# A change to a kernel

A Trainium2 kernel in raw Bass. Each change is traced through the code before it is run; then its result is given, and at the end why.

## The inputs

From the reference program:

~~~python
D_MODEL = 1024
BATCH = 1
SEQ = 128
DEPTH = 2
DEC_BATCH = 1
DEC_SEQ = 256
PAST_LEN = 128
F32 = jnp.float32
GRID_W = 64
BLOCK = 128
ROPE_BASE = 10000.0
NEG = -1e30
LN_EPS = 1e-5
RMS_EPS = 1e-6
HY_W = 256
HY_BANDS = 16
HY_EMB = 1 + 2 * HY_BANDS
HY_FFN = 64
HY_SIN_FREQ = 1.0
HY_FAST_DECAY = 0.3
HY_SLOW_DECAY = 1.5
HY_TARGET = 1e-2
WIN_HEADS = 4
WIN_KV_HEADS = 2
WIN_HD = 64
WINDOW = 128
RET_HEADS = 4
RET_DK = 64
RET_DV = 128
MLA_HEADS = 4
MLA_Q_LORA = 256
MLA_KV_LORA = 128
MLA_NOPE = 64
MLA_ROPE = 32
MLA_V = 64
N_EXPERTS = 16
N_GROUPS = 4
TOP_K = 2
D_EXPERT = 256
ROUTE_SCALE = 2.5
N_BRANCH = 4
ALPHA = (2.0 * DEPTH) ** 0.25
BETA = (8.0 * DEPTH) ** -0.25
COL_SIZES = (3 * HY_W,
             WIN_HEADS * WIN_HD, WIN_KV_HEADS * WIN_HD, WIN_KV_HEADS * WIN_HD,
             RET_HEADS * RET_DK, RET_HEADS * RET_DK, RET_HEADS * RET_DV, RET_HEADS * RET_DV,
             MLA_Q_LORA, MLA_KV_LORA, MLA_ROPE,
             N_BRANCH * D_MODEL)
~~~

The reference program's inputs, by name, type and shape:

~~~text
x_prompt: float32 [1, 128, 1024]
x_sample: float32 [1, 256, 1024]
cache_win_k: float32 [1, 2, 128, 2, 64]
cache_win_v: float32 [1, 2, 128, 2, 64]
cache_mla_ckv: float32 [1, 2, 128, 128]
cache_mla_krope: float32 [1, 2, 128, 32]
state_ret_fwd: float32 [1, 2, 4, 64, 128]
state_ret_bwd: float32 [1, 2, 4, 64, 128]
c: float32 [1, 1024]
c_ctx: float32 [1024]
w_ada: float32 [2, 1024, 6144]
b_ada: float32 [2, 6144]
w_in: float32 [2, 1024, 7328]
hy_conv_w: float32 [2, 3, 768]
hy_conv_b: float32 [2, 768]
hy_w1: float32 [2, 33, 64]
hy_b1: float32 [2, 64]
hy_w2: float32 [2, 64, 64]
hy_b2: float32 [2, 64]
hy_w3: float32 [2, 64, 1024]
hy_bias: float32 [2, 2, 256]
win_sink: float32 [2, 4]
ret_decay_fwd: float32 [2, 4]
ret_decay_bwd: float32 [2, 4]
mla_q_norm: float32 [2, 256]
mla_kv_norm: float32 [2, 128]
mla_w_uq: float32 [2, 256, 384]
mla_w_ukv: float32 [2, 128, 512]
w_br_a: float32 [2, 256, 1024]
w_br_b: float32 [2, 256, 1024]
w_br_c: float32 [2, 512, 1024]
w_br_d: float32 [2, 256, 1024]
w_out: float32 [2, 1024, 1024]
ln1_g: float32 [2, 1024]
ln1_b: float32 [2, 1024]
ln2_g: float32 [2, 1024]
ln2_b: float32 [2, 1024]
router_w: float32 [1024, 16]
router_b: float32 [16]
moe_w_gate: float32 [2, 16, 1024, 256]
moe_w_up: float32 [2, 16, 1024, 256]
moe_w_down: float32 [2, 16, 256, 1024]
~~~

## The kernel

This version passes the check below. Parts that the changes do not touch are left out, as marked.

~~~python
import math
from contextlib import ExitStack
import numpy as np
import concourse.bass as bass
from concourse import mybir
F32 = mybir.dt.float32
F32R = mybir.dt.float32r
BF16 = mybir.dt.bfloat16
ALU = mybir.AluOpType
ACT = mybir.ActivationFunctionType
AX = mybir.AxisListType
P = 128
D = 1024
DT = D // P
DEPTH = 2
LP, LS = 128, 256
TOK = LP + LS
NT = TOK // P
GRID_W = 64
SEG = ((0, LP), (LP, TOK))
HYC = 256
BANDS, HY_FFN = 16, 64
HY_EMB = 1 + 2 * BANDS
HEADS = 4
WIN_HD = 64
NOPE, ROPE, MV = 64, 32, 64
QK = NOPE + ROPE
DV = 128
N_EXPERTS, N_GROUPS, D_EXPERT = 16, 4, 256
EPG = N_EXPERTS // N_GROUPS
ROUTE_SCALE = 2.5
ALPHA = (2.0 * DEPTH) ** 0.25
LN_EPS, RMS_EPS = 1e-5, 1e-6
NEG = -1e30
TWO_PI_A = 6.28125
TWO_PI_B = 2.0 * math.pi - TWO_PI_A
ROUND = 1.5 * 2.0 ** 23
PI_BELOW = 3.1415925
SLOTS = 6
MIX_SLOTS = 4
SPLIT_SLOTS = 3
OUT_HELD = 4
BANKS = 8
ADA_UNITS = 4
ADA_BLOCKS = 6 * D // (ADA_UNITS * P)
ADA_FIRST = 2 * D // (ADA_UNITS * P)
FT = 3
GROUP = 32
GROUPS = P // GROUP
def reader(unit):
    if unit.startswith("ada"):
        n = int(unit[3:])
        return f"a{n // ADA_UNITS}" if n % ADA_UNITS == ADA_UNITS - 1 else None
    if unit.startswith("out"):
        return f"out{NT - 1}1" if unit == f"out{DT - 1}" else None
    if unit.startswith("br"):
        return unit[:3] + "3"
    if unit[:2] in ("rv", "rg", "cq", "ck"):
        n = int(unit[2])
        return None if n % 2 == 0 else unit[:2] + (str(n // 2) if unit[0] == "r" else "") + str(NT - 1)
    if unit == "krope":
        return "krp"
    if unit[0] == "g" and unit[1:].isdigit():
        return "gate" + unit[1:]
    return unit
def gate(d, b):
    return (f"gate{d}{b}", [f"g{d}{b}"], [f"gate{d}{b}"])
def ada(n):
    return (f"a{n}", [f"ada{ADA_UNITS * n + i}" for i in range(ADA_UNITS)], [f"a{n}"])
def mod(n):
    return (f"m{n}", [], [f"m{n}"])
def stages():
    s = [ada(0), ada(1), ada(2), ada(3), mod(0), mod(1), mod(2), mod(3),
         ("hT", [], [f"hT{d}" for d in range(DT)]),
         ("fil1", [], ["fil1"]),
         ("hy", [f"hy{i}" for i in range(6)], [f"hy{i}" for i in range(6)]),
         ("fil2", [], ["fil2"]),
         ("rk", ["rk0", "rk1"], ["rk0", "rk1"]),
         ("rq", ["rq0", "rq1"], ["rq0", "rq1"]),
         ("fil3", [], [f"fil3{t}{o}" for t in range(FT) for o in range(2)]),
         ("vT", [], [f"vT{t}" for t in range(NT)]),
         ("rv0", ["rv0", "rv1"], [f"rv0{t}" for t in range(NT)]),
# ... lines 83 to 87 left out
         ("rg1", ["rg2", "rg3"], [f"rg1{t}" for t in range(NT)]),
         ("uT", [], [f"uT{t}" for t in range(NT)]),
         ("wq", ["wq0", "wq1"], ["wq0", "wq1"]),
         ("wk", ["wk"], ["wk"]),
         ("U1", [], [f"U1{f}" for f in range(FT)])]
    for h in range(HEADS):
        s += [(f"ra{h}", [], [f"ra{h}a", f"ra{h}b"])]
        s += [gate(0, h)]
        s += [(f"ro{h}", [], [f"ro{h}"])]
    s += [("yu", [], ["yu0", "yu1"]),
          ("kr", [], ["kr"]),
          ("qkrot", [], ["pq", "pk"]),
          ("kBo", [], ["kBo"]),
          ada(4),
          ("cq", ["cq0", "cq1"], [f"cq{t}" for t in range(NT)]),
          mod(4),
          ("ck", ["ck0", "ck1"], [f"ck{t}" for t in range(NT)]),
          ("krp", ["krope"], ["krp"]),
          ("rs", [], ["rsf", "rsb"])]
    for t in range(NT):
        s += [(f"sB{t}", [], [f"sB{t}{h}" for h in range(HEADS)])]
        if t == 1:
            s += [("dT", [], ["cqT0", "cqT1", "ckT", "krO"])]
        s += [[gate(1, 0)], [gate(1, 1), gate(1, 2)], [gate(1, 3), gate(2, 0)]][t] + [ada(5 + t)]
        s += [(f"pB{t}", [], [f"pB{t}{h}" for h in range(HEADS)]), mod(5 + t), (f"oB{t}", [], [f"oB{t}"])]
    s += [("qD", [], [f"qD{h}" for h in range(HEADS)]),
          ("rK", [], ["rK"]),
          ("kD", [], [f"kD{h}" for h in range(HEADS)]),
          ("vD", [], ["vD0", "vD1"]),
          ("rD", [], ["rD0", "rD1"]),
          ada(8), mod(8)]
    for t in range(NT):
        s += [(f"sD{t}", [], [f"sD{t}{h}" for h in range(HEADS)])]
        s += [[gate(2, 1), gate(2, 2)], [gate(2, 3), gate(3, 0)], [gate(3, 1), gate(3, 2)]][t] + [ada(9 + t)]
        s += [(f"pD{t}", [], [f"pD{t}{h}" for h in range(HEADS)]), mod(9 + t), (f"oD{t}", [], [f"oD{t}"])]
    s += [gate(3, 3),
          ("ycT", [], [f"ycT{k}" for k in range(4)]),
          ]
    for d in range(DT):
        if d >= 4:
            s += [gate(d, b) for b in range(4)]
        s += [(f"br{d}", [f"br{d}a", f"br{d}b"], [f"br{d}{b}" for b in range(4)])]
    s += [("g1", [], [f"g1{c}{h}" for c in range(2) for h in range(2)]),
          ("out", [f"out{k}" for k in range(DT)], [f"out{t}{h}" for t in range(NT) for h in range(2)]),
          ("g2", [], [f"g2{c}{h}" for c in range(2) for h in range(2)]),
          ("h2T", [], [f"h2T{d}" for d in range(DT)]),
          ("rt", [], ["rt"]),
# ... lines 135 to 137 left out
UNITS = [u for _, us, _ in stages() for u in us]
JOBS = [j for _, _, js in stages() for j in js]
UNIT_AT = {u: i for i, u in enumerate(UNITS)}
UNITS_BEFORE = [len(UNITS[s::MIX_SLOTS]) if s < MIX_SLOTS else 0 for s in range(SLOTS)]
UNITS_LAYER = [n + N_EXPERTS for n in UNITS_BEFORE]
MOE_SLOT = [(MIX_SLOTS + j) % SLOTS for j in range(SLOTS)]
IN_UNITS = ([f"hy{i}" for i in range(6)] + ["rk0", "rk1", "rq0", "rq1"] + [f"rv{i}" for i in range(4)]
            + [f"rg{i}" for i in range(4)] + ["wq0", "wq1", "wk", "cq0", "cq1", "ck0", "ck1", "krope"]
            + [f"g{d}{b}" for d in range(DT) for b in range(4)])
SPLIT_UNITS = [u for u in UNITS if u in IN_UNITS]
HALF_UNITS = [u for u in SPLIT_UNITS if reader(u) is None]
ITEMS = [i for n, us, _ in stages() if us for i in ([n] if n[0] == "a" else us)]
SPLIT_AHEAD = {ITEMS[i - 1]: u for i, u in enumerate(ITEMS) if u in SPLIT_UNITS and i and u != SPLIT_UNITS[0]}
SUM_JOBS = [f"sum{t}{h}" for t in range(NT) for h in range(2)]
JOB_AT = {j: i for i, j in enumerate(JOBS)}
JOBS_BEFORE = [len(JOBS[b::BANKS]) for b in range(BANKS)]
assert JOB_AT["cbT"] % BANKS > 1
GATE_BANK, UP_BANK, SUM_BANK = 0, 1, 2
JOBS_LAYER = [n + (2 * N_EXPERTS if b < SUM_BANK else 1) for b, n in enumerate(JOBS_BEFORE)]
JOB_AT |= {j: BANKS * JOBS_BEFORE[SUM_BANK + n] + SUM_BANK + n for n, j in enumerate(SUM_JOBS)}
PARTS = [("conv_w", 18), ("conv_b", 6), ("hy_bias", 4), ("hy_b1", 1), ("hy_b2", 1), ("hy_w1", HY_FFN),
         ("hy_w2", HY_FFN), ("decay", 12), ("q_norm", 2), ("b_ada", 48), ("sink", HEADS), ("kv_norm", 128),
         ("s0f", 2 * DV), ("s0b", 2 * DV), ("ctx_k", LP), ("ctx_v", 2 * WIN_HD), ("ctx_ckv", LP), ("ctx_kr", LP),
         ("w_uq", 2 * HEADS * QK), ("w_ukv", HEADS * (NOPE + MV))]
PART_AT = {}
_at = 0
for _n, _w in PARTS:
    PART_AT[_n] = (_at, _w)
    _at += _w
N_PARAM = _at
CONSTS = [("fwd_s", 2 * 2 * LS), ("fwd_p", 2 * LP), ("inv_s", 2 * 2 * LS), ("inv_p", 2 * LP), ("zT", TOK),
# ... lines 169 to 171 left out
CONST_AT = {}
_at = 0
for _n, _w in CONSTS:
    CONST_AT[_n] = (_at, _w)
    _at += _w
N_CONST = _at
def shape_constants():
    c = {}
    def dft(L):
        w = np.pi * (np.arange(L) + 0.5) / L
        a = np.arange(L)[:, None] * w[None, :]
        return np.cos(a), np.sin(a)
    def by_tile(a):
        return a.reshape(-1, P, a.shape[1]).transpose(1, 0, 2)
# ... lines 186 to 205 left out
    def swap(n, half):
        m = np.zeros((n, n))
        for i in range(n):
            j = i + half if (i // half) % 2 == 0 else i - half
            m[j, i] = 1.0
        return m
    def rope(rot):
        nf = rot // 4
        inv = np.float32(10000.0) ** (-np.arange(nf, dtype=np.float32) / nf)
        row = np.repeat(np.arange(LS // GRID_W, dtype=np.float32), GRID_W)
        col = np.tile(np.arange(GRID_W, dtype=np.float32), LS // GRID_W)
        ang = np.concatenate([row[:, None] * inv, col[:, None] * inv], -1)
        co, si = np.cos(ang).T, np.sin(ang).T
        return np.concatenate([co, co], 0), np.concatenate([-si, si], 0)
# ... lines 220 to 224 left out
    c["cos_b"], c["sin_b"] = np.tile(cb, (2, 1)), np.tile(sb, (2, 1))
# ... lines 226 to 237 left out
    for n, w in (("row_sel", 2), ("expert_sel", N_EXPERTS)):
        c[n] = np.tile(np.eye(GROUP)[:, :w], (GROUPS, 1))
    block = np.concatenate([np.asarray(c[n], np.float32).reshape(P, w) for n, w in CONSTS], 1)
# ... lines 241 to 243 left out
def build(nc, x_in, cond, units_ada, units_in, units_br, units_out, units_moe, params, hy_w3, ln_rows, router_w,
          router_b, consts, dist, hy_decay, y_prompt, y_sample, new_k, new_v, new_ckv, new_krope, new_rf, new_rb):
    x_dram = nc.dram_tensor("x_of_layer", [P, NT, D], F32, kind="Internal").ap()
    comb_dram = nc.dram_tensor("combine_rows", [N_EXPERTS, TOK], F32, kind="Internal").ap()
    with ExitStack() as ctx:
        def sb(name, shape):
            return ctx.enter_context(nc.sbuf_tensor(name, shape, F32))
        def raw_sem(name):
            return ctx.enter_context(nc.semaphore(name))
        psum = ctx.enter_context(nc.psum_tensor("psum", [P, BANKS, 512], F32))
# ... lines 254 to 256 left out
        X = sb("X", [P, NT, D])
        hT_at = nc.sbuf_base
        sb("hT", [P, DT, TOK])
# ... lines 260 to 267 left out
        R1 = sb("R1", [P, 10752])
        GR = sb("GR", [P, 6144])
        RE = sb("RE", [P, 3328])
# ... lines 271 to 293 left out
        def split(name, *shape):
            t = nc.alloc_sbuf_tensor_at(name, [P, *shape], F32R, offset=split_at[0])
            split_at[0] += 4 * int(np.prod(shape))
            assert split_at[0] <= mixers_end
            return t
# ... lines 299 to 307 left out
        def region(t, at, *shape):
            n = int(np.prod(shape))
            v = t[:, at:at + n]
            if len(shape) == 2:
                return v.rearrange("p (a b) -> p a b", a=shape[0])
            if len(shape) == 3:
                return v.rearrange("p (a b c) -> p a b c", a=shape[0], b=shape[1])
            return v
        def part(name):
            a, w = PART_AT[name]
            return prm[:, a:a + w]
        def const(name):
            a, w = CONST_AT[name]
            return cst[:, a:a + w]
        Kc, Ks = region(R1, 0, FT, 512), region(R1, 1536, FT, 512)
        zc = region(R1, 3072, 6, TOK)
        U = region(R1, 5376, FT, 2, HYC)
# ... lines 325 to 334 left out
        qD = region(R1, 2784, HEADS, TOK)
        kD = region(R1, 4320, HEADS, 512)
# ... lines 337 to 351 left out
        E = region(RE, 0, HEADS, 4, P)
        AT = region(RE, 2048, 2, 640)
        dst = region(RE, 2048, 6, P)
        S = region(RE, 0, HEADS, TOK)
        PT = region(RE, 1536, HEADS, TOK)
# ... lines 357 to 360 left out
        ycT = rv[:, :, :].rearrange("p a b -> p (a b)")[:, 0:4 * TOK].rearrange("p (a b) -> p a b", a=4)
        ident = const("ident")
        uq = part("w_uq").rearrange("p (a b) -> p a b", a=2)
        ukv = part("w_ukv").rearrange("p (a b) -> p a b", a=HEADS)
        comb = region(R1, 7680, NT, N_EXPERTS)
        combT = region(R1, 7680 + 64, TOK)
        scores = region(R1, 7680 + 512, NT * N_GROUPS, EPG)
        kout = region(R1, 9216, P)
        fc = region(RE, TOK, TOK)
        sqj = region(RE, 2048, 256)
        upd = region(RE, 0, 2, 512)
        mod_rows = ([region(R1, 512 * n, 512) for n in range(ADA_FIRST)]
                    + [region(R1, 9472 + 512 * (n % 2), 512) for n in range(ADA_FIRST, ADA_BLOCKS)])
        rows = region(R1, 7680 + 1024, 640)
        rt_rows = region(R1, 9472, TOK)
        comb_rows = comb_dram.rearrange("(a b) (c n) -> a b c n", b=2, c=1)
        slot_loaded = [raw_sem(f"slot_loaded{s}") for s in range(SLOTS)]
        layer_free = raw_sem("layer_free")
        filled = [raw_sem(f"bank_filled{b}") for b in range(BANKS)]
        drained = [raw_sem(f"bank_drained{b}") for b in range(BANKS)]
        zeros = ctx.enter_context(nc.sbuf_tensor("zeros", [P, 512], BF16))
        per_layer = {}
        def sem(name, increments):
            s = raw_sem(name)
            per_layer[name] = increments
            return s
        def nth(l, s, k):
            return l * per_layer[s.name] + k
# ... lines 389 to 465 left out
        def settle(eng):
            eng.sem_inc(settled, 1)
        def bank(job):
            return JOB_AT[job] % BANKS
        def filling(l, job):
            return l * JOBS_LAYER[bank(job)] + JOB_AT[job] // BANKS + 2
        def draining(l, job):
            return l * JOBS_LAYER[bank(job)] + JOB_AT[job] // BANKS + 1
        def slot_of(unit):
            return UNIT_AT[unit] % MIX_SLOTS
        def loading(l, unit):
            s = slot_of(unit)
            return l * (16 * UNITS_LAYER[s]) + 16 * (UNIT_AT[unit] // MIX_SLOTS + 1)
        def wait_read(eng, l, u):
            if (job := reader(u)) is not None:
                eng.wait_ge(filled[bank(job)], filling(l, job))
                psum[:, bank(job), :]
            elif u.startswith("ada"):
                n = int(u[3:])
                eng.wait_ge(ada_used, nth(l, ada_used, (ADA_UNITS - 1) * (n // ADA_UNITS) + n % ADA_UNITS + 1))
            elif u in HALF_UNITS:
                eng.wait_ge(half_used, nth(l, half_used, HALF_UNITS.index(u) + 1))
            else:
                eng.wait_ge(out_used, nth(l, out_used, int(u[3:]) + 1))
        block = ctx.enter_context(nc.Block())
        @block.sync
        def _(sp):
# ... lines 493 to 497 left out
            def source(l, u):
                if u.startswith("ada"):
                    return units_ada[l, int(u[3:])]
                if u.startswith("br"):
                    return units_br[l, 2 * int(u[2]) + "ab".index(u[3])]
                if u.startswith("out"):
                    return units_out[l, int(u[3:])]
                return units_in[l, IN_UNITS.index(u)]
            def slot(s):
                return ring[:, s, :, :].rearrange("p a b -> p (a b)")
            with sp.Fori(0, DEPTH) as l:
                for i, u in enumerate(UNITS):
                    s = i % MIX_SLOTS
                    if i >= MIX_SLOTS:
                        wait_read(sp, l, UNITS[i - MIX_SLOTS])
                    else:
                        sp.wait_ge(w_lo_ready, nth(l, w_lo_ready, MOE_SLOT.index(s) + 1))
# ... lines 515 to 534 left out
        def _(pe):
# ... lines 536 to 581 left out
            def turn_rows(job, parts):
                pe.wait_ge(drained[bank(job)], draining(l, job))
                o = psum[:, bank(job), :]
                at = 0
                for a in parts:
                    n, m = a.shape[0], a.shape[1]
                    i = nc.tensor.transpose(o[0:m, at:at + n], a, ident[0:n, 0:n])
                    at += n
                i.then_inc(filled[bank(job)], 1)
            def do_gate(d, b):
                project(f"g{d}{b}", f"gate{d}{b}")
# ... lines 593 to 633 left out
            def modulation_columns(n):
                pe.wait_ge(mod_rows_ready, nth(l, mod_rows_ready, n + 1))
                pe.wait_ge(drained[bank(f"m{n}")], draining(l, f"m{n}"))
                o = psum[:, bank(f"m{n}"), :]
                for j in range(ADA_UNITS):
                    i = mm(o[:, 2 * j:2 * j + 2], mod_rows[n][:, j * P:(j + 1) * P], const("row_sel"),
                           start=True, stop=True)
                i.then_inc(filled[bank(f"m{n}")], 1)
            def rows_of(job, col, ready):
                pe.wait_ge(mod_ready, nth(l, mod_ready, ready))
                for c in range(2):
                    for h in range(2):
                        pe.wait_ge(drained[bank(f"{job}{c}{h}")], draining(l, f"{job}{c}{h}"))
                        o = psum[:, bank(f"{job}{c}{h}"), :]
                        for d in range(4):
                            i = mm(o[:, d * P:(d + 1) * P],
                                   modT[:, col + 4 * h + d, c:c + 1].to_broadcast([P, P]), ident, start=True, stop=True)
                        i.then_inc(filled[bank(f"{job}{c}{h}")], 1)
# ... lines 652 to 668 left out
            def attend_turn(n, t):
                pe.wait_ge(prob_ready, nth(l, prob_ready, (0 if n == "B" else 3) + t + 1))
                for h in range(HEADS):
                    turn_rows(f"p{n}{t}{h}", [S[:, h, c * P:(c + 1) * P] for c in range(1 if t == 0 else 3)])
# ... lines 673 to 692 left out
            for name, us, js in stages():
# ... lines 694 to 777 left out
                elif name.startswith("ro"):
# ... lines 779 to 784 left out
                    A = AT[:, h % 2, :]
# ... lines 786 to 827 left out
                elif name == "qD":
                    pe.wait_ge(dT_ready, nth(l, dT_ready, 3))
                    for h in range(HEADS):
                        pe.wait_ge(drained[bank(f"qD{h}")], draining(l, f"qD{h}"))
                        o = psum[:, bank(f"qD{h}"), :]
                        for k in range(2):
                            i = mm(o[0:QK, 0:TOK], uq[:, k, h * QK:(h + 1) * QK], cqT[:, k, :],
                                   start=k == 0, stop=k == 1)
                        i.then_inc(filled[bank(f"qD{h}")], 1)
                elif name == "rK":
                    pe.wait_ge(krr_ready, nth(l, krr_ready, 1))
# ... lines 839 to 843 left out
                elif name == "kD":
                    for h in range(HEADS):
                        pe.wait_ge(drained[bank(f"kD{h}")], draining(l, f"kD{h}"))
                        o = psum[:, bank(f"kD{h}"), :]
                        w = ukv[:, h, 0:NOPE]
                        mm(o[0:NOPE, 0:TOK], w, ckvT, start=True, stop=True)
                        mm(o[0:NOPE, TOK:512], w, part("ctx_ckv"), start=True, stop=True).then_inc(filled[bank(f"kD{h}")], 1)
                elif name == "vD":
                    for x in range(2):
# ... lines 853 to 859 left out
                elif name == "rD":
                    pe.wait_ge(qD_ready, nth(l, qD_ready, 4))
                    for x in range(2):
                        pe.wait_ge(drained[bank(f"rD{x}")], draining(l, f"rD{x}"))
                        o = psum[:, bank(f"rD{x}"), :]
                        settle(pe)
                        for y in range(2):
                            i = mm(o[NOPE:QK, y * LS:(y + 1) * LS], const("perm_d")[NOPE:QK, :],
                                   qD[NOPE:QK, 2 * x + y, LP:TOK], start=True, stop=True)
                        i.then_inc(filled[bank(f"rD{x}")], 1)
                elif name[:2] in ("sB", "sD"):
                    n, t = name[1], int(name[2])
# ... lines 872 to 903 left out
                    for b, n in enumerate((2, 2, 4, 2)):
                        pe.wait_ge(drained[bank(f"br{d}{b}")], draining(l, f"br{d}{b}"))
                        o = psum[:, bank(f"br{d}{b}"), :]
                        for k in range(n):
                            w = (wa if at < 5 else wb)[:, at % 5, :]
                            i = mm(o[:, 0:TOK], w, src[at], start=k == 0, stop=k == n - 1)
                            at += 1
                        i.then_inc(filled[bank(f"br{d}{b}")], 1)
                elif name == "g1":
                    rows_of("g1", 16, 6)
                elif name == "g2":
                    rows_of("g2", 40, ADA_BLOCKS)
                elif name == "out":
                    pe.wait_ge(merged_ready, nth(l, merged_ready, 8))
                    for j in js:
                        pe.wait_ge(drained[bank(j)], draining(l, j))
                        psum[:, bank(j), :]
                    def out_product(k, t):
                        w = ring[:, slot_of(f"out{k}"), :, :].rearrange("p a b -> p (a b)")
                        for h in range(2):
                            i = mm(psum[:, bank(js[2 * t + h]), :], merged[:, k, t * P:(t + 1) * P],
                                   w[:, h * 512:(h + 1) * 512], start=k == 0, stop=k == DT - 1,
                                   skip_group_check=True)
                            if k == DT - 1:
                                i.then_inc(filled[bank(js[2 * t + h])], 1)
                        if k < DT - 1 and t == NT - 1:
                            i.then_inc(out_used, 1)
# ... lines 931 to 977 left out
            def down_tile(f, t):
                hi, lo = w_hi[:, (4 + f) % SPLIT_SLOTS, :], w_lo[:, (4 + f) % SPLIT_SLOTS, :]
                a_hi, a_lo = hid_hi[:, f, t * P:(t + 1) * P], hid_lo[:, f, t * P:(t + 1) * P]
                for h in range(2):
                    o, c = psum[:, SUM_BANK + 2 * t + h, :], slice(h * 512, (h + 1) * 512)
                    mm(o, a_hi, hi[:, c], start=False, stop=False, skip_group_check=True)
                    mm(o, a_hi, lo[:, c], start=False, stop=False, skip_group_check=True)
                    i = mm(o, a_lo, hi[:, c], start=False, stop=False, skip_group_check=True)
                return i
            def down(e, f):
                pe.wait_ge(w_lo_ready, l * (6 * N_EXPERTS) + e * 6 + SLOTS + 4 + f + 1)
                pe.wait_ge(hid_ready, l * 32 + e * 2 + f + 1)
                for t in range(NT):
                    i = down_tile(f, t)
                i.then_inc(down_used, 1)
            def close_tile(t):
                for b in (SUM_BANK + 2 * t, SUM_BANK + 2 * t + 1):
                    mm(psum[:, b, :], zeros[:, 0:P], zeros[:, :], start=False, stop=True,
                       skip_group_check=True).then_inc(filled[b], 1)
# ... lines 997 to 1028 left out
        def _(pool):
# ... lines 1030 to 1033 left out
            def product_s(order):
                pool.wait_ge(U_ready, nth(l, U_ready, 3 * order + 3))
                pool.wait_ge(K_ready, nth(l, K_ready, 6))
                if order == 1:
                    pool.wait_ge(filled[bank("yv1")], filling(l, "yv1"))
                    psum[:, bank("yv1"), :]
                o = slice(order * HYC, (order + 1) * HYC)
                nc.gpsimd.tensor_tensor(Ys, U[:, :, 0, :], Ks[:, :, o], ALU.mult)
                nc.gpsimd.tensor_tensor(hyB, U[:, :, 1, :], Kc[:, :, o], ALU.mult)
                pool.drain()
                nc.gpsimd.tensor_tensor(Ys, Ys, hyB, ALU.add).then_inc(Ys_ready, 1)
# ... lines 1045 to 1050 left out
            for name, us, js in stages():
# ... lines 1052 to 1070 left out
                elif name == "dT":
# ... lines 1072 to 1076 left out
                    pool.dma_start(new_krope[l], dtok[:, 0, 384:416]).then_inc(outs_stored, 16)
            wait_read(pool, l, SPLIT_UNITS[-1])
            pool.wait_ge(x_stored, nth(l, x_stored, 16))
            settle(pool)
# ... lines 1081 to 1098 left out
        def _(act):
            F = nc.scalar.activation
# ... lines 1101 to 1105 left out
            def rsqrt(a, b, value):
                act.wait_ge(var_ready, value)
                F(rstd[:, a:b], mv[:, a:b, 1], ACT.Ln)
                act.drain()
                return F(rstd[:, a:b], rstd[:, a:b], ACT.Exp, scale=-0.5)
            def next_var():
                var_turn[0] += 1
                return nth(l, var_ready, var_turn[0])
            def plain_norm(xn, t, value):
                rsqrt(NT + t, NT + t + 1, value)
                act.drain()
                F(nmean[:, t, 1:2], nmean[:, t, 0:1], ACT.Identity, scale=rstd[:, NT + t:NT + t + 1])
                act.drain()
                F(xn[:, t, :], X[:, t, :], ACT.Identity, scale=rstd[:, NT + t:NT + t + 1], bias=nmean[:, t, 1:2])
            def norms(xn):
                rsqrt(0, 1, next_var()).then_inc(rstd_ready, 1)
                rsqrt(1, 2, next_var()).then_inc(rstd_ready, 1)
                plain_norm(xn, 0, next_var())
                rsqrt(2, 3, next_var()).then_inc(rstd_ready, 1)
                plain_norm(xn, 1, next_var())
                plain_norm(xn, 2, next_var())
                act.drain().then_inc(xn_ready, 1)
            def take_gate(d, b):
                if d >= 4:
                    act.wait_ge(merged_ready, nth(l, merged_ready, d - 3))
                act.wait_ge(filled[bank(f"gate{d}{b}")], filling(l, f"gate{d}{b}"))
                F(gates[:, 4 * (d % 4) + b, :], psum[:, bank(f"gate{d}{b}"), 0:TOK], ACT.Sigmoid).then_inc(drained[bank(f"gate{d}{b}")], 1)
                act.drain().then_inc(gate_ready, 1)
            def high_part(e, j, layer_first=False):
                s = MOE_SLOT[j]
                act.wait_ge(slot_loaded[s], l * (16 * UNITS_LAYER[s]) + e * 16 + 16 * (UNITS_BEFORE[s] + 1))
                if layer_first:
                    pass
                elif j in (1, 2):
                    act.wait_ge(down_used, l * 32 + e * 2 + j)
                else:
                    b, n = {0: (UP_BANK, 0), 3: (GATE_BANK, 1), 4: (UP_BANK, 1), 5: (GATE_BANK, 2)}[j]
                    act.wait_ge(filled[b], l * JOBS_LAYER[b] + e * 2 + JOBS_BEFORE[b] + n + 1)
                F(w_hi[:, j % SPLIT_SLOTS, :], ring[:, s, :, :].rearrange("p a b -> p (a b)"), ACT.Copy)
                act.drain().then_inc(w_hi_ready, 1)
            def silu_gate(e, f):
                b = GATE_BANK
                act.wait_ge(filled[b], l * JOBS_LAYER[b] + e * 2 + JOBS_BEFORE[b] + f + 2)
                F(sg[:, f, :], psum[:, b, 0:TOK], ACT.Silu).then_inc(drained[b], 1)
                act.drain().then_inc(silu_ready, 1)
# ... lines 1151 to 1153 left out
            l = layer.enter_context(act.Fori(0, DEPTH))
            def high_of_unit(u):
                n = SPLIT_UNITS.index(u)
                act.wait_ge(slot_loaded[slot_of(u)], loading(l, u))
                if n >= 2:
                    wait_read(act, l, SPLIT_UNITS[n - 2])
                F(u_hi[:, n % 2, :], ring[:, slot_of(u), :, :].rearrange("p a b -> p (a b)"), ACT.Copy)
                act.drain().then_inc(u_hi_ready, 1)
            for name, us, js in stages():
                if name == "hT":
                    high_of_unit(SPLIT_UNITS[0])
                for item in [name] if name[0] == "a" else us:
                    if item in SPLIT_AHEAD:
                        high_of_unit(SPLIT_AHEAD[item])
                if name[0] == "a":
                    n = int(name[1:])
                    if n in (ADA_FIRST, ADA_FIRST + 1):
                        act.wait_ge(Yc_ready, nth(l, Yc_ready, 2))
                        act.wait_ge(Ys_ready, nth(l, Ys_ready, 2))
                    elif n > ADA_FIRST:
                        act.wait_ge(filled[bank(f"m{n - 2}")], filling(l, f"m{n - 2}"))
                        psum[:, bank(f"m{n - 2}"), :]
                    act.wait_ge(filled[bank(name)], filling(l, name))
                    F(mod_rows[n], psum[:, bank(name), :], ACT.Copy).then_inc(drained[bank(name)], 1)
                    act.drain().then_inc(mod_rows_ready, 1)
                elif name in ("hT", "h2T"):
                    act.wait_ge(mod_ready, nth(l, mod_ready, ADA_FIRST if name == "hT" else ADA_BLOCKS))
                    s, sc = (0, 8) if name == "hT" else (24, 32)
                    for d in range(1, DT, 2):
                        act.wait_ge(filled[bank(js[d])], filling(l, js[d]))
                        o = psum[:, bank(js[d]), :]
                        h = h32 if name == "hT" else h2
                        for c, (a, b) in enumerate(SEG):
# ... lines 1187 to 1189 left out
                        act.drain().then_inc(hT_odd, 1)
                        act.wait_ge(hT_even, nth(l, hT_even, (0 if name == "hT" else 4) + d // 2 + 1))
                        for dd in (d - 1, d):
                            F(x_hi[:, dd, :], h[:, dd, :], ACT.Copy)
# ... lines 1194 to 1199 left out
                elif name == "K":
                    for j in js:
                        f = int(j[2])
                        act.wait_ge(x_split, nth(l, x_split, DT))
                        act.wait_ge(filled[bank(j)], filling(l, j))
                        F((Kc if j[1] == "c" else Ks)[:, f, :], psum[:, bank(j), :], ACT.Copy).then_inc(drained[bank(j)], 1)
                        act.drain().then_inc(K_ready, 1)
                elif name == "vT":
# ... lines 1208 to 1223 left out
                elif name == "rk":
                    for j in range(2):
                        act.wait_ge(filled[bank(f"rk{j}")], filling(l, f"rk{j}"))
                        F(rk[:, j, :], psum[:, bank(f"rk{j}"), 0:TOK], ACT.Copy, scale=64.0 ** -0.5).then_inc(drained[bank(f"rk{j}")], 1)
                        act.drain().then_inc(rk_ready, 1)
                elif name == "rq":
                    for j in range(2):
                        act.wait_ge(filled[bank(f"rq{j}")], filling(l, f"rq{j}"))
                        F(rq[:, j, :], psum[:, bank(f"rq{j}"), 0:TOK], ACT.Copy).then_inc(drained[bank(f"rq{j}")], 1)
                        act.drain().then_inc(rq_ready, 1)
                elif name in ("rv0", "rv1"):
# ... lines 1235 to 1237 left out
                    for t in range(NT):
                        act.wait_ge(filled[bank(f"{name}{t}")], filling(l, f"{name}{t}"))
                        F(rv[:, t, c:c + 256], psum[:, bank(f"{name}{t}"), 0:256], ACT.Copy).then_inc(drained[bank(f"{name}{t}")], 1)
                        act.drain().then_inc(rv_ready, 1)
                elif name in ("rg0", "rg1"):
# ... lines 1243 to 1247 left out
                elif name in ("U0", "U1"):
                    for f in range(FT):
# ... lines 1250 to 1252 left out
                        act.wait_ge(filled[bank(f"{name}{f}")], filling(l, f"{name}{f}"))
                        F(U[:, f, :, :].rearrange("p a b -> p (a b)"), psum[:, bank(f"{name}{f}"), :], ACT.Copy).then_inc(drained[bank(f"{name}{f}")], 1)
                        act.drain().then_inc(U_ready, 1)
                elif name == "wq":
                    for j in range(2):
                        act.wait_ge(filled[bank(f"wq{j}")], filling(l, f"wq{j}"))
                        F(qB[:, j, :], psum[:, bank(f"wq{j}"), 0:TOK], ACT.Copy).then_inc(drained[bank(f"wq{j}")], 1)
                        act.drain().then_inc(qB_raw, 1)
                elif name == "wk":
                    act.wait_ge(filled[bank("wk")], filling(l, "wk"))
                    F(kB[:], psum[:, bank("wk"), 0:TOK], ACT.Copy).then_inc(drained[bank("wk")], 1)
                    act.drain().then_inc(kB_raw, 1)
                elif name.startswith("gate"):
# ... lines 1266 to 1268 left out
                elif name == "rs":
                    for x in range(2):
                        act.wait_ge(filled[bank(js[x])], filling(l, js[x]))
                        F(st_out[:, x, :], psum[:, bank(js[x]), :][0:64, :], ACT.Copy).then_inc(drained[bank(js[x])], 1)
                        act.drain().then_inc(st_ready, 1)
                    act.wait_ge(dtok_raw, nth(l, dtok_raw, 3))
# ... lines 1275 to 1294 left out
                elif name[:2] in ("pB", "pD"):
                    n = P if name[2] == "0" else TOK
                    for h in (1, 3):
                        act.wait_ge(filled[bank(js[h])], filling(l, js[h]))
                        F(PT[:, h, 0:n], psum[:, bank(js[h]), :][:, 0:n], ACT.Copy).then_inc(drained[bank(js[h])], 1)
                        act.drain().then_inc(PT_ready, 1)
                elif name == "dT":
# ... lines 1302 to 1305 left out
                    act.wait_ge(filled[bank("ckT")], filling(l, "ckT"))
                    F(ckvT, psum[:, bank("ckT"), 0:TOK], ACT.Copy).then_inc(drained[bank("ckT")], 1)
                    act.drain().then_inc(dT_ready, 1)
                elif name == "qD":
                    for h in range(HEADS):
                        act.wait_ge(filled[bank(js[h])], filling(l, js[h]))
                        F(qD[0:QK, h, :], psum[:, bank(js[h]), :][0:QK, 0:TOK], ACT.Copy).then_inc(drained[bank(js[h])], 1)
                        act.drain().then_inc(qD_ready, 1)
                elif name == "kD":
                    for h in range(HEADS):
                        act.wait_ge(filled[bank(js[h])], filling(l, js[h]))
                        F(kD[0:NOPE, h, :], psum[:, bank(js[h]), :][0:NOPE, :], ACT.Copy).then_inc(drained[bank(js[h])], 1)
                        act.drain().then_inc(kD_nope, 1)
                elif name == "vD":
# ... lines 1320 to 1347 left out
                elif name == "rt":
                    act.wait_ge(filled[bank("rt")], filling(l, "rt"))
                    F(rt_rows, psum[:, bank("rt"), 0:TOK], ACT.Copy).then_inc(drained[bank("rt")], 1)
                    act.drain().then_inc(rt_rows_ready, 1)
                elif name == "rl":
# ... lines 1353 to 1372 left out
        def _(dve):
            V = nc.vector
# ... lines 1375 to 1377 left out
            def variance(t, row):
                for h in range(2):
                    V.bn_stats(stats[:, t, h, :], X[:, t, h * 512:(h + 1) * 512])
                dve.drain()
                V.bn_aggr(mv[:, row, :], stats[:, t, :, :].rearrange("p a b -> p (a b)"))
                dve.drain()
                V.tensor_scalar(mv[:, row, 1:2], mv[:, row, 1:2], LN_EPS, None, ALU.add)
                if row >= NT:
                    V.tensor_scalar(nmean[:, t, 0:1], mv[:, row, 0:1], -1.0, None, ALU.mult)
                dve.drain().then_inc(var_ready, 1)
# ... lines 1388 to 1402 left out
            def product_c(order):
                dve.wait_ge(U_ready, nth(l, U_ready, 3 * order + 3))
                dve.wait_ge(K_ready, nth(l, K_ready, 6))
                o = slice(order * HYC, (order + 1) * HYC)
                V.tensor_tensor(Yc, U[:, :, 0, :], Kc[:, :, o], ALU.mult)
                V.tensor_tensor(hyA, U[:, :, 1, :], Ks[:, :, o], ALU.mult)
                dve.drain()
                V.tensor_tensor(Yc, Yc, hyA, ALU.subtract)
                dve.drain().then_inc(Yc_ready, 1)
            def scaled_sum(js, gbc, t):
                for h in range(2):
                    c = slice(h * 512, h * 512 + 512)
                    j = js[2 * t + h]
                    dve.wait_ge(filled[bank(j)], filling(l, j))
                    V.tensor_tensor(upd[:, h, :], psum[:, bank(j), :], gbc[:, min(t, 1), c],
                                    ALU.mult).then_inc(drained[bank(j)], 1)
                dve.drain()
                V.scalar_tensor_tensor(out=X[:, t, :], in0=X[:, t, :], scalar=ALPHA,
                                       in1=upd.rearrange("p a b -> p (a b)"), op0=ALU.mult, op1=ALU.add)
                dve.drain()
            def norm_rows(t, g_row):
                rs_turn[0] += 1
                dve.wait_ge(rstd_ready, nth(l, rstd_ready, rs_turn[0]))
                V.scalar_tensor_tensor(out=X[:, t, :], in0=X[:, t, :], scalar=mv[:, t, 0:1], in1=lnr[:, g_row, :],
                                       op0=ALU.subtract, op1=ALU.mult)
                dve.drain()
                V.scalar_tensor_tensor(out=X[:, t, :], in0=X[:, t, :], scalar=rstd[:, t:t + 1],
                                       in1=lnr[:, g_row + 1, :], op0=ALU.mult, op1=ALU.add)
                dve.drain()
# ... lines 1432 to 1444 left out
            def low_part(it, i, j):
                dve.wait_ge(w_hi_ready, l * (6 * N_EXPERTS) + it * 12 + 6 * i + j + 1)
                V.tensor_tensor(w_lo[:, j % SPLIT_SLOTS, :], ring[:, MOE_SLOT[j], :, :].rearrange("p a b -> p (a b)"),
                                w_hi[:, j % SPLIT_SLOTS, :].bitcast(F32), ALU.subtract)
                dve.drain().then_inc(w_lo_ready, 1)
# ... lines 1450 to 1464 left out
            def second_expert(it):
                for j in range(4):
                    low_part(it, 1, j)
                hidden(it, 1, 0)
                low_part(it, 1, 4)
                low_part(it, 1, 5)
                hidden(it, 1, 1)
# ... lines 1472 to 1475 left out
            def low_of_input(name, d):
                dve.wait_ge(x_hi_ready, nth(l, x_hi_ready, (0 if name == "hT" else DT) + d + 1))
                if name == "hT":
                    if d == 0:
                        dve.wait_ge(x_stored, nth(l, x_stored, 16))
                    V.tensor_tensor(x_lo[:, d, :], h32[:, d, :], x_hi[:, d, :].bitcast(F32), ALU.subtract)
                    dve.drain().then_inc(x_split, 1)
                else:
                    V.tensor_tensor(h_lo[:, d, :], h2[:, d, :], h_hi[:, d, :].bitcast(F32), ALU.subtract)
                    dve.drain().then_inc(h_split, 1)
            def low_of_unit(u):
                n = SPLIT_UNITS.index(u)
                dve.wait_ge(u_hi_ready, nth(l, u_hi_ready, n + 1))
                V.tensor_tensor(ring_lo[:, slot_of(u), :], ring[:, slot_of(u), :, :].rearrange("p a b -> p (a b)"),
                                u_hi[:, n % 2, :].bitcast(F32), ALU.subtract)
                dve.drain().then_inc(u_lo_ready, 1)
            for name, us, js in stages():
                if name == "hT":
                    low_of_unit(SPLIT_UNITS[0])
                for item in [name] if name[0] == "a" else us:
                    if name != "hy" and item in SPLIT_AHEAD:
                        low_of_unit(SPLIT_AHEAD[item])
                if name[0] == "m":
                    n = int(name[1:])
                    at = ADA_UNITS * n
                    m = modT[:, at:at + ADA_UNITS, :]
                    bias = part("b_ada")[:, at:at + ADA_UNITS].rearrange("p (a b) -> p a b", b=1).to_broadcast(
                        [P, ADA_UNITS, 2])
                    o = psum[:, bank(name), 0:2 * ADA_UNITS].rearrange("p (a b) -> p a b", b=2)
                    dve.wait_ge(filled[bank(name)], filling(l, name))
                    if at // DT in (1, 4):
# ... lines 1507 to 1537 left out
                        V.tensor_tensor(ftmp, psum[:, bank(j), :], hydec[:, t, :], ALU.mult).then_inc(drained[bank(j)], 1)
                        dve.drain()
                        c = slice(o * HYC, (o + 1) * HYC)
                        V.tensor_tensor(hs[:, t, c], ftmp[:, 0:HYC], ftmp[:, HYC:512], ALU.add)
                        V.tensor_tensor(hd[:, t, c], ftmp[:, 0:HYC], ftmp[:, HYC:512], ALU.subtract)
                        dve.drain().then_inc(taps_ready, 1)
                elif name == "hy":
                    cw = part("conv_w").rearrange("p (a b) -> p a b", a=6)
                    for n in range(6):
                        low_of_unit(SPLIT_AHEAD[us[n]])
                        dve.wait_ge(filled[bank(js[n])], filling(l, js[n]))
                        o = psum[:, bank(js[n]), :]
                        z = zc[:, n, :]
                        V.tensor_scalar(z, o[:, 0:TOK], cw[:, n, 1:2], part("conv_b")[:, n:n + 1], ALU.mult, ALU.add)
                        dve.drain()
                        for a, b in SEG:
                            V.scalar_tensor_tensor(out=z[:, a + 1:b], in0=o[:, a:b - 1], scalar=cw[:, n, 0:1],
                                                   in1=z[:, a + 1:b], op0=ALU.mult, op1=ALU.add)
                        dve.drain()
# ... lines 1557 to 1594 left out
                elif name.startswith("ra"):
# ... lines 1596 to 1606 left out
                    A = AT[:, h % 2, :]
# ... lines 1608 to 1670 left out
                elif name in ("cq", "ck"):
                    for t in range(NT):
                        dve.wait_ge(filled[bank(f"{name}{t}")], filling(l, f"{name}{t}"))
                        o = psum[:, bank(f"{name}{t}"), :]
                        if name == "cq":
                            V.tensor_copy(dtok[:, t, 0:256], o[:, 0:256]).then_inc(drained[bank(f"cq{t}")], 1)
                        else:
                            V.tensor_copy(vB[:, t, :], o[:, 0:P])
                            V.tensor_copy(dtok[:, t, 256:384], o[:, P:256]).then_inc(drained[bank(f"ck{t}")], 1)
                            dve.drain().then_inc(dtok_raw, 1)
                            dve.sem_inc(vB_ready, 1)
# ... lines 1682 to 1739 left out
                    V.tensor_copy(krr, psum[:, bank("krp"), 0:TOK]).then_inc(drained[bank("krp")], 1)
# ... lines 1741 to 1794 left out
                elif name == "rl":
                    dve.wait_ge(scores_ready, nth(l, scores_ready, 1))
                    G = NT * N_GROUPS
# ... lines 1798 to 1803 left out
                    def ranks(v, n, rank, big, ties):
# ... lines 1805 to 1807 left out
                        B = big.rearrange("p (g e a) -> p g e a", e=EPG, a=EPG)
                        T = ties.rearrange("p (g e a) -> p g e a", e=EPG, a=EPG)
# ... lines 1810 to 1870 left out
def kernel(**inputs):
# ... lines 1872 to 1874 left out
    def k_tiles(w):
        n = w.shape[2] // P
        return np.ascontiguousarray(w.reshape(w.shape[0], DT, P, n, P).transpose(0, 3, 2, 1, 4)).reshape(
            w.shape[0], n, P, DT * P)
    def k_halves(w):
        n = w.shape[2] // 256
        return w.reshape(w.shape[0], 2, DT // 2, P, n, 256).transpose(0, 4, 1, 3, 2, 5).reshape(
            w.shape[0], 2 * n, P, DT * P)
    w_in = a["w_in"]
    at = np.cumsum([0, 768, 256, 128, 128, 256, 256, 512, 512, 256, 128, 32, 4096])
    hy, wq, wk, wv, rq, rk, rv, rg, cq, ck, kr, g = (w_in[:, :, at[i]:at[i + 1]] for i in range(12))
# ... lines 1886 to 1914 left out
    def rows(x, n=P, at=0):
        out = np.zeros((DEPTH, P, int(np.prod(x.shape[2:]))), np.float32)
        out[:, at:at + x.shape[1]] = x.reshape(x.shape[0], x.shape[1], -1)
        return out
    def wide(x):
        return np.broadcast_to(x[:, None], (DEPTH, P) + x.shape[1:])
    def pairs(x):
        return np.stack([np.repeat(x[:, [2 * j, 2 * j + 1]], 64, 1) for j in range(2)], 2)
    def state(x):
        return x[0].reshape(DEPTH, 2, 2, 64, DV).transpose(0, 2, 3, 1, 4).reshape(DEPTH, P, 2, DV)
# ... lines 1925 to 1943 left out
    blocks = []
# ... lines 1945 to 1954 left out
    args = {n: nc.dram_tensor(n, v.shape, mybir.dt.from_np(v.dtype), kind="ExternalInput").ap()
# ... lines 1956 to 1959 left out
    for n, shape in outs.items():
        args[n] = nc.dram_tensor(n, shape, F32, kind="ExternalOutput").ap()
# ... lines 1962 to 1968 left out
~~~

## The check

Each version is built for the chip and then run in the instruction-level simulator with its race detector on. The run must end, and the outputs must be finite and agree with the reference within bounds. A version can fail by a data race, a semaphore race, a deadlock, NaN or inf, wrong values, a read of memory that it has not written, or a refusal by the build. The simulator fills memory that was never written with NaN and refuses most reads of bytes that still belong to an earlier tile.

## Change 1, to the kernel above

~~~diff
--- before.py
+++ after.py
@@ -41,7 +41,7 @@
 SPLIT_SLOTS = 3
 OUT_HELD = 4
 BANKS = 8
-ADA_UNITS = 4
+ADA_UNITS = 2
 ADA_BLOCKS = 6 * D // (ADA_UNITS * P)
 ADA_FIRST = 2 * D // (ADA_UNITS * P)
 FT = 3
@@ -70,7 +70,7 @@
 def mod(n):
     return (f"m{n}", [], [f"m{n}"])
 def stages():
-    s = [ada(0), ada(1), ada(2), ada(3), mod(0), mod(1), mod(2), mod(3),
+    s = [ada(n) for n in range(ADA_FIRST)] + [mod(n) for n in range(ADA_FIRST)] + [
          ("hT", [], [f"hT{d}" for d in range(DT)]),
          ("fil1", [], ["fil1"]),
          ("hy", [f"hy{i}" for i in range(6)], [f"hy{i}" for i in range(6)]),
@@ -94,35 +94,37 @@
         s += [(f"ra{h}", [], [f"ra{h}a", f"ra{h}b"])]
         s += [gate(0, h)]
         s += [(f"ro{h}", [], [f"ro{h}"])]
+    blocks = iter(range(ADA_FIRST, ADA_BLOCKS))
+    def block():
+        n = next(blocks)
+        return [ada(n)] + ([mod(n - 1)] if n > ADA_FIRST else [])
     s += [("yu", [], ["yu0", "yu1"]),
           ("kr", [], ["kr"]),
           ("qkrot", [], ["pq", "pk"]),
           ("kBo", [], ["kBo"]),
-          ada(4),
-          ("cq", ["cq0", "cq1"], [f"cq{t}" for t in range(NT)]),
-          mod(4),
-          ("ck", ["ck0", "ck1"], [f"ck{t}" for t in range(NT)]),
-          ("krp", ["krope"], ["krp"]),
+          ("cq", ["cq0", "cq1"], [f"cq{t}" for t in range(NT)]), *block(),
+          ("ck", ["ck0", "ck1"], [f"ck{t}" for t in range(NT)]), *block(),
+          ("krp", ["krope"], ["krp"]), *block(),
           ("rs", [], ["rsf", "rsb"])]
     for t in range(NT):
         s += [(f"sB{t}", [], [f"sB{t}{h}" for h in range(HEADS)])]
         if t == 1:
             s += [("dT", [], ["cqT0", "cqT1", "ckT", "krO"])]
-        s += [[gate(1, 0)], [gate(1, 1), gate(1, 2)], [gate(1, 3), gate(2, 0)]][t] + [ada(5 + t)]
-        s += [(f"pB{t}", [], [f"pB{t}{h}" for h in range(HEADS)]), mod(5 + t), (f"oB{t}", [], [f"oB{t}"])]
-    s += [("qD", [], [f"qD{h}" for h in range(HEADS)]),
+        for d, b in ([(1, 0)], [(1, 1), (1, 2)], [(1, 3), (2, 0)])[t]:
+            s += [gate(d, b), *block()]
+        s += [(f"pB{t}", [], [f"pB{t}{h}" for h in range(HEADS)]), (f"oB{t}", [], [f"oB{t}"])]
+    s += [("qD", [], [f"qD{h}" for h in range(HEADS)]), *block(),
           ("rK", [], ["rK"]),
-          ("kD", [], [f"kD{h}" for h in range(HEADS)]),
+          ("kD", [], [f"kD{h}" for h in range(HEADS)]), *block(),
           ("vD", [], ["vD0", "vD1"]),
-          ("rD", [], ["rD0", "rD1"]),
-          ada(8), mod(8)]
+          ("rD", [], ["rD0", "rD1"]), *block()]
     for t in range(NT):
         s += [(f"sD{t}", [], [f"sD{t}{h}" for h in range(HEADS)])]
-        s += [[gate(2, 1), gate(2, 2)], [gate(2, 3), gate(3, 0)], [gate(3, 1), gate(3, 2)]][t] + [ada(9 + t)]
-        s += [(f"pD{t}", [], [f"pD{t}{h}" for h in range(HEADS)]), mod(9 + t), (f"oD{t}", [], [f"oD{t}"])]
-    s += [gate(3, 3),
-          ("ycT", [], [f"ycT{k}" for k in range(4)]),
-          ]
+        for d, b in ([(2, 1), (2, 2)], [(2, 3), (3, 0)], [(3, 1), (3, 2)])[t]:
+            s += [gate(d, b)] + (block() if (d, b) != (3, 2) else [])
+        s += [(f"pD{t}", [], [f"pD{t}{h}" for h in range(HEADS)]), (f"oD{t}", [], [f"oD{t}"])]
+    s += [mod(ADA_BLOCKS - 1), gate(3, 3),
+          ("ycT", [], [f"ycT{k}" for k in range(4)])]
     for d in range(DT):
         if d >= 4:
             s += [gate(d, b) for b in range(4)]
@@ -146,8 +148,18 @@
             + [f"g{d}{b}" for d in range(DT) for b in range(4)])
 SPLIT_UNITS = [u for u in UNITS if u in IN_UNITS]
 HALF_UNITS = [u for u in SPLIT_UNITS if reader(u) is None]
-ITEMS = [i for n, us, _ in stages() if us for i in ([n] if n[0] == "a" else us)]
-SPLIT_AHEAD = {ITEMS[i - 1]: u for i, u in enumerate(ITEMS) if u in SPLIT_UNITS and i and u != SPLIT_UNITS[0]}
+SPLIT_AT = {}
+_read, _next = set(), 0
+for _n, _us, _ in stages():
+    SPLIT_AT[_n] = []
+    for _more in ([], _us[:-1]):
+        _read |= set(_more)
+        while (_n[0] not in "ampo" and _next < len(SPLIT_UNITS) and SPLIT_UNITS[max(_next - 2, 0)] in _read | {"hy0"}
+               and UNITS[UNIT_AT[SPLIT_UNITS[_next]] - MIX_SLOTS] in _read):
+            SPLIT_AT[_n].append(SPLIT_UNITS[_next])
+            _next += 1
+    _read |= set(_us)
+assert _next == len(SPLIT_UNITS)
 SUM_JOBS = [f"sum{t}{h}" for t in range(NT) for h in range(2)]
 JOB_AT = {j: i for i, j in enumerate(JOBS)}
 JOBS_BEFORE = [len(JOBS[b::BANKS]) for b in range(BANKS)]
@@ -369,8 +381,8 @@
         fc = region(RE, TOK, TOK)
         sqj = region(RE, 2048, 256)
         upd = region(RE, 0, 2, 512)
-        mod_rows = ([region(R1, 512 * n, 512) for n in range(ADA_FIRST)]
-                    + [region(R1, 9472 + 512 * (n % 2), 512) for n in range(ADA_FIRST, ADA_BLOCKS)])
+        mod_rows = ([region(R1, ADA_UNITS * P * n, ADA_UNITS * P) for n in range(ADA_FIRST)]
+                    + [region(R1, 9472 + ADA_UNITS * P * (n % 2), ADA_UNITS * P) for n in range(ADA_FIRST, ADA_BLOCKS)])
         rows = region(R1, 7680 + 1024, 640)
         rt_rows = region(R1, 9472, TOK)
         comb_rows = comb_dram.rearrange("(a b) (c n) -> a b c n", b=2, c=1)
@@ -910,7 +922,7 @@
                             at += 1
                         i.then_inc(filled[bank(f"br{d}{b}")], 1)
                 elif name == "g1":
-                    rows_of("g1", 16, 6)
+                    rows_of("g1", 16, 3 * DT // ADA_UNITS)
                 elif name == "g2":
                     rows_of("g2", 40, ADA_BLOCKS)
                 elif name == "out":
@@ -1160,11 +1172,8 @@
                 F(u_hi[:, n % 2, :], ring[:, slot_of(u), :, :].rearrange("p a b -> p (a b)"), ACT.Copy)
                 act.drain().then_inc(u_hi_ready, 1)
             for name, us, js in stages():
-                if name == "hT":
-                    high_of_unit(SPLIT_UNITS[0])
-                for item in [name] if name[0] == "a" else us:
-                    if item in SPLIT_AHEAD:
-                        high_of_unit(SPLIT_AHEAD[item])
+                for u in SPLIT_AT.get(name, []):
+                    high_of_unit(u)
                 if name[0] == "a":
                     n = int(name[1:])
                     if n in (ADA_FIRST, ADA_FIRST + 1):
@@ -1174,7 +1183,7 @@
                         act.wait_ge(filled[bank(f"m{n - 2}")], filling(l, f"m{n - 2}"))
                         psum[:, bank(f"m{n - 2}"), :]
                     act.wait_ge(filled[bank(name)], filling(l, name))
-                    F(mod_rows[n], psum[:, bank(name), :], ACT.Copy).then_inc(drained[bank(name)], 1)
+                    F(mod_rows[n], psum[:, bank(name), 0:ADA_UNITS * P], ACT.Copy).then_inc(drained[bank(name)], 1)
                     act.drain().then_inc(mod_rows_ready, 1)
                 elif name in ("hT", "h2T"):
                     act.wait_ge(mod_ready, nth(l, mod_ready, ADA_FIRST if name == "hT" else ADA_BLOCKS))
@@ -1490,11 +1499,9 @@
                                 u_hi[:, n % 2, :].bitcast(F32), ALU.subtract)
                 dve.drain().then_inc(u_lo_ready, 1)
             for name, us, js in stages():
-                if name == "hT":
-                    low_of_unit(SPLIT_UNITS[0])
-                for item in [name] if name[0] == "a" else us:
-                    if name != "hy" and item in SPLIT_AHEAD:
-                        low_of_unit(SPLIT_AHEAD[item])
+                if name != "hy":
+                    for u in SPLIT_AT.get(name, []):
+                        low_of_unit(u)
                 if name[0] == "m":
                     n = int(name[1:])
                     at = ADA_UNITS * n
@@ -1544,7 +1551,8 @@
                 elif name == "hy":
                     cw = part("conv_w").rearrange("p (a b) -> p a b", a=6)
                     for n in range(6):
-                        low_of_unit(SPLIT_AHEAD[us[n]])
+                        if n < len(SPLIT_AT["hy"]):
+                            low_of_unit(SPLIT_AT["hy"][n])
                         dve.wait_ge(filled[bank(js[n])], filling(l, js[n]))
                         o = psum[:, bank(js[n]), :]
                         z = zc[:, n, :]
~~~

### Trace

1. The hunks, in order.
- `ADA_UNITS = 2`: `ADA_BLOCKS` goes 12 to 24, `ADA_FIRST` 4 to 8. This touches jobs a and m, their banks, `ada_used`, `mod_rows_ready` and `mod_ready`.
- `stages()`, head: a0..a7, then m0..m7, ahead of "hT".
- `stages()`, middle: `block()` emits ada(n) followed by mod(n-1), from "cq" through gate (3, 1); the last mod follows oD2.
- `SPLIT_AT` replaces `ITEMS` and `SPLIT_AHEAD`. It decides before which stage ScalarE and VectorE split each unit, so it touches `u_hi`, `u_hi_ready`, `u_lo_ready` and `slot_loaded`.
- `mod_rows`: pieces of 256 columns in R1.
- g1: the wait count becomes `3 * DT // ADA_UNITS`.
- ScalarE loop: `high_of_unit` runs for `SPLIT_AT.get(name, [])` at the head of each stage.
- ScalarE copy of an ada job: now 0:256 of its bank.
- VectorE loop: the same for `low_of_unit`, with stage "hy" handled separately inside its n loop.

2. Do the blocks come out even? `block()` is called after cq, ck and krp (n = 8, 9, 10), five times in the B loop (11..15), after qD, kD and rD (16, 17, 18), and in the D loop for (2,1), (2,2), (2,3), (3,0), (3,1) (19..23). That is 16 = 24 - 8, so `next(blocks)` never runs dry. mod(8)..mod(22) come from the blocks and mod(23) from the line after the loop. The counts match.

3. What does the new job count do to the banks? Twelve more a jobs and twelve more m jobs add 24, which is 3 per bank. `JOB_AT["cbT"] % BANKS` is therefore unchanged once all the added jobs lie ahead of cbT, and the `> 1` assertion keeps its result.

4. Do the rows fit? For n < 8 the regions are 256n..256n+256, covering R1 0..2048 as before. Later ones are 9472..9984, a subset of the former 9472..10496. Reuse at n >= 10 waits on `filled[bank(f"m{n - 2}")]`; m8 is issued after a9 and before a10, so that wait can be met. n = 8 and 9 take the Yc/Ys waits. The ScalarE copy has 256 columns on both sides. `modulation_columns` reads j = 0, 1 of 128 columns each. On shapes and order this closes.

5. Counts: `wait_read` for an even ada unit n gives n // 2 + 1, one `ada_used` per block. For g1, 12 blocks of 2 cover columns 0..23, and it reads 16..23. The `per_layer` figures are declared in left-out lines, so nothing further is concluded about them.

6. Now the `SPLIT_AT` scan by hand. Unit order: ada0..ada15 are indices 0..15, and hy0..hy5 are 16..21, because "hT" and "fil1" have no units. `SPLIT_UNITS` starts hy0, hy1, hy2, and so on. The stages a0..a7 and m0..m7 are excluded by `_n[0] not in "ampo"`, but their units enter `_read`. On reaching "hT", `_read` = {ada0..ada15}.
- `_next` = 0: `SPLIT_UNITS[max(-2, 0)]` is hy0, which is in `_read | {"hy0"}`; UNITS[12] = ada12 is read. hy0 is appended.
- `_next` = 1: the index is max(-1, 0) = 0, again hy0, true; ada13 is read. hy1 is appended.
- `_next` = 2: the index is 0, genuinely this time, and again hy0. The set still contains "hy0" by the literal, although stage "hy" has not been reached; UNITS[14] = ada14 is read. hy2 is appended.
- `_next` = 3: SPLIT_UNITS[1] = hy1 is not in the set. Stop.
Hence SPLIT_AT["hT"] = [hy0, hy1, hy2].

7. Is the third one harmless? ScalarE at the head of "hT", before any of that stage's work, calls `high_of_unit("hy2")` with n = 2. The slot load may complete: the sync queue waits only for ada14, whose `ada_used` a7 supplies. Then `if n >= 2: wait_read(act, l, SPLIT_UNITS[n - 2])` becomes wait_read of hy0. `reader("hy0")` falls through to `return unit`: "ada", "out" and "br" do not match, "hy" is not in the two-letter list, and the g test fails. So ScalarE executes `act.wait_ge(filled[bank("hy0")], filling(l, "hy0"))`.

8. Can TensorE fill hy0 while ScalarE stands there? Jobs: a0..a7 are 0..7, m0..m7 are 8..15, hT0..hT7 are 16..23, fil1 is 24, hy0 is 25. hy0 has bank 1, index 3: in layer 0 `filling` = 3 + 2 = 5 and `draining` = 4. hT1 is job 17, bank 1, index 2, with `filling` 4. So `filled[1]` reaches 4 at hT1 and 5 only at hy0. The body of `project` is left out. Still, hy0 reuses the bank that hT1 occupied, and hT1 is drained by ScalarE: `for d in range(1, DT, 2)` waits for js[1] and reads `psum[:, bank(js[d]), :]`, all after the blocked wait in ScalarE's program. The input to hy0 is also missing, since `F(x_hi[:, dd, :], h[:, dd, :], ACT.Copy)` sits in that same stage.

9. Is there an escape through queue order? The wait is on ScalarE's own stream, and the Trainium skill's PSUM page says its queue is strict FIFO, so the hT copies cannot pass it. VectorE at "hT" calls `low_of_unit` for hy0, hy1 and hy2; the last waits `u_hi_ready` >= 3, while ScalarE has given only 2. VectorE is therefore blocked before its even hT drains as well, and fil1 (bank 0, where hT0 lay) cannot proceed either. The cycle is ScalarE waits for hy0, hy0 waits for hT1's drain and `x_hi`, and those wait for ScalarE. It holds on every schedule of the first layer.

10. Could an earlier refusal come first? `assert _next == len(SPLIT_UNITS)`: by "g1", after br7, every split unit and its predecessors are in `_read`, so the while loop empties the list at the latest there. The index `UNIT_AT - 4` is at least 12, never negative. `|` binds before `in`, so the test is as evaluated in step 6. No buffer grows.

11. The remaining place: stage "hy" on VectorE. SPLIT_AT["hy"] takes hy3, hy4, hy5 and rk0 in the second pass with hy0..hy4 counted as read, and rk1 stops at hy5. Four calls fit in six trips. The run does not get this far.

12. Weighing: blocks, banks, rows and wait counts close on the printed lines. The one fault is certain and early: the literal `{"hy0"}` admits hy2 into the head of stage "hT", where its wait for the fill of hy0 precedes the work that hy0 needs. The forecast is a deadlock in layer 0 near the start.

Verdict before the run: it deadlocks (chance of passing: 3 in 100).

### Result

The version deadlocked.

~~~text
DeadlockException: Deadlock detected!
simulate(): machine quiescent with 7 timeline(s) still parked — deadlock:
  Core 0: PE waits for ACT, ACT waits for PE.
  The program has branches, so an instruction said to be still to come may never run.
  Core 0: PE is stuck at I-1492 (EventSemaphore, just before kernel.py:711): bank_drained0 (Sem115) is 3 and must be >= 4. ACT I-5556 (Activation, kernel.py:1186) adds 1 on each pass of its loop, and ACT is stuck in that loop at I-5605; 41 more instructions would add to it.
  Core 0: ACT is stuck at I-5605 (Activation, kernel.py:1172): bank_filled1 (Sem108) is 4 and must be >= 5. PE I-1238 (Matmult, kernel.py:640) adds 1 on each pass of its loop, and PE is stuck in that loop at I-1492; 43 more instructions would add to it.
  Core 0: SP is stuck at I-8921 (FusedRegOps, just before kernel.py:528): bank_filled1 (Sem108) is 4 and must be >= 5. PE I-1238 (Matmult, kernel.py:640) adds 1 on each pass of its loop, and PE is stuck in that loop at I-1492; 43 more instructions would add to it.
  Core 0: PL is stuck at I-5403 (RegisterAlu, just before kernel.py:1053): U_ready (Sem158) is 0 and must be >= 3. ACT I-5829 (Drain, just before kernel.py:1263) would add 1, but comes 141 instructions after I-5605, where ACT is stuck; 5 more instructions would add to it.
  Core 0: DVE is stuck at I-6996 (TensorTensor, kernel.py:1498): u_hi_ready (Sem127) is 2 and must be >= 3. ACT I-5593 (Drain, just before kernel.py:1172) adds 1 on each pass of its loop, and ACT is stuck in that loop at I-5605; 57 more instructions would add to it.
~~~

## Trying a fix

Steps 6 to 9 found this: the literal `"hy0"` puts hy2 in "hT". ACT's bank_filled1 4 against 5 is hy0's fill; DVE's u_hi_ready 2 against 3 is hy2. A repair must exempt only the first two units from the look-back.

~~~diff
--- before.py
+++ after.py
@@ -155,5 +155,5 @@
     for _more in ([], _us[:-1]):
         _read |= set(_more)
-        while (_n[0] not in "ampo" and _next < len(SPLIT_UNITS) and SPLIT_UNITS[max(_next - 2, 0)] in _read | {"hy0"}
+        while (_n[0] not in "ampo" and _next < len(SPLIT_UNITS) and (_next < 2 or SPLIT_UNITS[_next - 2] in _read)
                and UNITS[UNIT_AT[SPLIT_UNITS[_next]] - MIX_SLOTS] in _read):
             SPLIT_AT[_n].append(SPLIT_UNITS[_next])
~~~

"hT" now gets hy0 and hy1 only. Stage "hy" gets hy2, hy3, hy4, hy5 and rk0: five calls in VectorE's six trips, each low part made before TensorE needs it. Later lists do not change, as their look-back never met the literal. The risk is what the deadlock hid: increments per layer declared in left-out lines, the reshaped ada products, and hy1's earlier split in layer 1. These probably hold, so a pass is more likely than not. Chance of passing: 82 in 100.

The patched version passed the check.

The pass confirms that the ring of waits is gone and that no second fault stood behind it in the simulator; the patched version was not run on a chip. The patch cures the fault. It gives up only the early split of hy2, which could not be met at "hT", and keeps the smaller blocks and the scan. The left-out increments per layer, which the forecast named as a risk, hold as far as the check goes. The printed lines show no other place to mend.

## Why change 1 failed

The deciding rule is in the code: a wait must not stand ahead of the work, in the same engine's stream, that leads to its increment. A chip would hang too, since ScalarE's queue is strict FIFO by the Trainium skill's PSUM page (not run). Before the change, `SPLIT_AHEAD` tied each split to the item one place earlier, which put hy2 at stage "hy", after ScalarE's hT work.

The trace in hindsight. The forecast was right, and by the real cause. Step 6 decided it by scanning `_next` = 2 by hand, and steps 7 to 9 followed the wait; they hold against the message. TensorE stops at fil1, which step 9 mentions: fil1 is index 3 of bank 0, so it needs `bank_drained0` at 4, and the drain of hT0 is missing. ScalarE's loop takes only the odd hT jobs, so that drain falls to VectorE, whose lines are left out and which waits for `u_hi_ready`; the ACT line that the message names for this semaphore is the copy of an ada job. The drain of hT1 in step 8 is a further need of hy0, which comes after fil1 in TensorE's stream. Step 8 marked the body of `project` as left out, and step 5 left the `per_layer` figures open.

To carry over. When a schedule table decides where an engine's waits are placed, run the generating scan for its first entries and test each clamped index or seeded exemption at the first value where it should no longer apply; then check that the awaited fill does not depend on work later in the same engine's stream.
